# A change to a kernel

A Trainium2 kernel in Tile for eight cores. Each change is traced through the code before it is run; then its result is given, and at the end why.

## The reference

~~~python
import jax, jax.numpy as jnp
from jax import lax
import numpy as np
D_MODEL = 1024
BATCH = 1
SEQ = 2048
DEPTH = 1
HEAD_DIM = 64
N_HEADS = D_MODEL // HEAD_DIM
N_HEADS_A = N_HEADS // 2
N_KV_A = N_HEADS_A // 4
N_HEADS_B = N_HEADS - N_HEADS_A
N_KV_B = N_HEADS_B // 4
D_FF = 4 * D_MODEL
GRID_W = 64
BLOCK = 128
WINDOW = 128
N_BUCKETS = 32
MAX_DISTANCE = 128
ROPE_THETA = 10000.0
EPS = 1e-6
NEG_INF = -1e30
IN_WIDTHS = (N_HEADS_A * HEAD_DIM, N_KV_A * HEAD_DIM, N_KV_A * HEAD_DIM,
             N_HEADS_B * HEAD_DIM, N_KV_B * HEAD_DIM, N_KV_B * HEAD_DIM)
IN_TOTAL = sum(IN_WIDTHS)
kernel_name = "hybrid_axial_global_window_sink_encoder"
def rmsnorm(x, g):
    xf = x.astype(jnp.float32)
    y = xf * lax.rsqrt(jnp.mean(xf * xf, axis=-1, keepdims=True) + EPS)
    return (y * g.astype(jnp.float32)).astype(x.dtype)
def _rope_half(x, ang):
    cos = jnp.cos(ang).astype(x.dtype)
    sin = jnp.sin(ang).astype(x.dtype)
    x1, x2 = jnp.split(x, 2, axis=-1)
    return jnp.concatenate([x1 * cos - x2 * sin, x2 * cos + x1 * sin], axis=-1)
def axial_rope(x, row, col):
    half = HEAD_DIM // 2
    nf = half // 2
    freqs = ROPE_THETA ** (-jnp.arange(nf, dtype=jnp.float32) / nf)
    ang_r = row.astype(jnp.float32)[:, None] * freqs[None, :]
    ang_c = col.astype(jnp.float32)[:, None] * freqs[None, :]
    return jnp.concatenate([_rope_half(x[..., :half], ang_r),
                            _rope_half(x[..., half:], ang_c)], axis=-1)
def t5_bucket(rel):
    nb = N_BUCKETS // 2
    ret = (rel > 0).astype(jnp.int32) * nb
    n = jnp.abs(rel)
    max_exact = nb // 2
    nf = jnp.maximum(n, 1).astype(jnp.float32)
    large = max_exact + (jnp.log(nf / max_exact) / np.float32(np.log(MAX_DISTANCE / max_exact))
                         * (nb - max_exact)).astype(jnp.int32)
    large = jnp.minimum(large, nb - 1)
    return ret + jnp.where(n < max_exact, n, large)
def global_axial_gqa(q, k, v, gq, gk):
    bsz, s_len = q.shape[0], q.shape[1]
    rows = s_len // GRID_W
    row = jnp.repeat(jnp.arange(rows, dtype=jnp.int32), GRID_W)
    col = jnp.tile(jnp.arange(GRID_W, dtype=jnp.int32), rows)
    q = rmsnorm(q, gq).transpose(0, 2, 1, 3)
    k = rmsnorm(k, gk).transpose(0, 2, 1, 3)
    v = v.transpose(0, 2, 1, 3)
    q = axial_rope(q, row, col)
    k = axial_rope(k, row, col)
    grp = N_HEADS_A // N_KV_A
    nblk = s_len // BLOCK
    qb = jnp.moveaxis(q.reshape(bsz, N_KV_A, grp, nblk, BLOCK, HEAD_DIM), 3, 0)
    scale = HEAD_DIM ** -0.5
    def one_block(qblk):
        s = jnp.einsum('bkgqd,bksd->bkgqs', qblk, k).astype(jnp.float32) * scale
        p = jax.nn.softmax(s, axis=-1).astype(v.dtype)
        return jnp.einsum('bkgqs,bksd->bkgqd', p, v)
    o = lax.map(one_block, qb)
    return o.transpose(1, 0, 4, 2, 3, 5).reshape(bsz, s_len, N_HEADS_A * HEAD_DIM)
def window_sink_gqa(q, k, v, sink, rel_table):
    bsz, s_len = q.shape[0], q.shape[1]
    grp = N_HEADS_B // N_KV_B
    nblk = s_len // BLOCK
    span = 3 * BLOCK
    qb = jnp.moveaxis(q.transpose(0, 2, 1, 3).reshape(bsz, N_KV_B, grp, nblk, BLOCK, HEAD_DIM), 3, 0)
    pad = ((0, 0), (0, 0), (BLOCK, BLOCK), (0, 0))
    kp = jnp.pad(k.transpose(0, 2, 1, 3), pad)
    vp = jnp.pad(v.transpose(0, 2, 1, 3), pad)
    a = jnp.arange(BLOCK, dtype=jnp.int32)
    c = jnp.arange(span, dtype=jnp.int32)
    rel = c[None, :] - BLOCK - a[:, None]
    band = jnp.abs(rel) <= WINDOW
    bias = rel_table[t5_bucket(rel)]
    bias = bias.transpose(2, 0, 1).reshape(N_KV_B, grp, BLOCK, span).astype(jnp.float32)
    sink_l = sink.reshape(N_KV_B, grp, 1).astype(jnp.float32)
    scale = HEAD_DIM ** -0.5
    def one_block(args):
        qblk, n = args
        start = n * BLOCK
        kblk = lax.dynamic_slice_in_dim(kp, start, span, axis=2)
        vblk = lax.dynamic_slice_in_dim(vp, start, span, axis=2)
        kpos = start - BLOCK + c
        valid = band & ((kpos >= 0) & (kpos < s_len))[None, :]
        s = jnp.einsum('bkgqd,bksd->bkgqs', qblk, kblk).astype(jnp.float32) * scale + bias
        s = jnp.where(valid, s, NEG_INF)
        m = jnp.maximum(jnp.max(s, axis=-1), sink_l)
        p = jnp.exp(s - m[..., None])
        denom = jnp.sum(p, axis=-1) + jnp.exp(sink_l - m)
        w = (p / denom[..., None]).astype(vblk.dtype)
        return jnp.einsum('bkgqs,bksd->bkgqd', w, vblk)
    o = lax.map(one_block, (qb, jnp.arange(nblk, dtype=jnp.int32)))
    return o.transpose(1, 0, 4, 2, 3, 5).reshape(bsz, s_len, N_HEADS_B * HEAD_DIM)
def setup_float32(seed: int = 0) -> dict:
    key = jax.random.key(0)
    ks = jax.random.split(key, 16)
    f32 = jnp.float32
    def gain(k, shape):
        return 1.0 + 0.02 * jax.random.normal(k, shape, f32)
    return {
        "x": jax.random.normal(ks[0], (BATCH, SEQ, D_MODEL), f32),
        "w_in": jax.random.normal(ks[1], (DEPTH, D_MODEL, IN_TOTAL), f32) * D_MODEL ** -0.5,
        "w_o": jax.random.normal(ks[2], (DEPTH, D_MODEL, D_MODEL), f32) * D_MODEL ** -0.5,
        "g_pre_mix": gain(ks[3], (DEPTH, D_MODEL)),
        "g_post_mix": gain(ks[4], (DEPTH, D_MODEL)),
        "q_norm_a": gain(ks[5], (DEPTH, HEAD_DIM)),
        "k_norm_a": gain(ks[6], (DEPTH, HEAD_DIM)),
        "sink_b": 0.5 * jax.random.normal(ks[7], (DEPTH, N_HEADS_B), f32),
        "rel_bias": 0.5 * jax.random.normal(ks[8], (N_BUCKETS, N_HEADS_B), f32),
        "g_pre_ffn": gain(ks[9], (DEPTH, D_MODEL)),
        "w_ffn_up": jax.random.normal(ks[10], (DEPTH, D_MODEL, D_FF), f32) * D_MODEL ** -0.5,
        "w_ffn_down": jax.random.normal(ks[11], (DEPTH, D_FF, D_MODEL), f32) * D_FF ** -0.5,
        "g_post_ffn": gain(ks[12], (DEPTH, D_MODEL)),
    }
def reference_float32(x, w_in, w_o, g_pre_mix, g_post_mix, q_norm_a, k_norm_a, sink_b, rel_bias,
              g_pre_ffn, w_ffn_up, w_ffn_down, g_post_ffn):
    bsz, s_len, _ = x.shape
    split_idx = [int(i) for i in np.cumsum(IN_WIDTHS)[:-1]]
    for l in range(DEPTH):
        h = rmsnorm(x, g_pre_mix[l])
        proj = h @ w_in[l]
        qa, ka, va, qb, kb, vb = jnp.split(proj, split_idx, axis=-1)
        qa = qa.reshape(bsz, s_len, N_HEADS_A, HEAD_DIM)
        ka = ka.reshape(bsz, s_len, N_KV_A, HEAD_DIM)
        va = va.reshape(bsz, s_len, N_KV_A, HEAD_DIM)
        qb = qb.reshape(bsz, s_len, N_HEADS_B, HEAD_DIM)
        kb = kb.reshape(bsz, s_len, N_KV_B, HEAD_DIM)
        vb = vb.reshape(bsz, s_len, N_KV_B, HEAD_DIM)
        out_a = global_axial_gqa(qa, ka, va, q_norm_a[l], k_norm_a[l])
        out_b = window_sink_gqa(qb, kb, vb, sink_b[l], rel_bias)
        mix = jnp.concatenate([out_a, out_b], axis=-1) @ w_o[l]
        x = x + rmsnorm(mix, g_post_mix[l])
        h = rmsnorm(x, g_pre_ffn[l])
        u = jax.nn.relu(h @ w_ffn_up[l])
        f = (u * u) @ w_ffn_down[l]
        x = x + rmsnorm(f, g_post_ffn[l])
    return x
_drawn_inputs = setup_float32
def setup_float32(seed=0):
    import zlib
    import numpy as np
    out = dict(_drawn_inputs(seed))
    spreads = {}
    factors = {'g_post_mix': 10.369,
     'q_norm_a': 8.0,
     'k_norm_a': 8.0,
     'sink_b': 64.0,
     'g_pre_ffn': 37.899,
     'g_post_ffn': 59.894}
    for name, (base, spread) in spreads.items():
        noise = np.random.default_rng([zlib.crc32(name.encode()), seed]).standard_normal(out[name].shape)
        drawn = base * np.exp(spread * noise) if base else spread * noise
        out[name] = __import__('jax').numpy.asarray(drawn.astype(out[name].dtype))
    for name, factor in factors.items():
        out[name] = (out[name] * factor).astype(out[name].dtype)
    return out
def setup_inputs():
    return {k: jnp.asarray(v).astype(jnp.bfloat16) for k, v in setup_float32(0).items()}
def reference(**inputs):
    out = reference_float32(**{k: v.astype(jnp.float32) for k, v in inputs.items()})
    return jax.tree.map(lambda v: v.astype(jnp.bfloat16), out)
~~~

## The kernel

This version passes the check below.

~~~python
import numpy as np
import ml_dtypes
import concourse.bass as bass
import concourse.tile as tile
from concourse import mybir
from concourse.libnrt import PhysicalAddress
from concourse.replica_groups import get_dma_mask_from_physical, logical_to_physical_core_id
F32 = mybir.dt.float32
BF = mybir.dt.bfloat16
FH = mybir.dt.float16
AF = mybir.ActivationFunctionType
OP = mybir.AluOpType
AX = mybir.AxisListType
GROUPS = [list(range(8))]
EPS = 1e-6
NEG = -1e30
KSC = 256.0
TWO_KSC = float(np.array([KSC, KSC], np.float16).view(np.float32)[0])
WD_FREE = 2
def input_shard_spec():
    return {"x": (None, ("core_a", "core_b", "hbm"), None)}
def _rope_tables():
    freqs = 10000.0 ** (-np.arange(16, dtype=np.float64) / 16)
    s = np.arange(2048)
    ar = (s // 64)[:, None] * freqs[None, :]
    ac = (s % 64)[:, None] * freqs[None, :]
    c = np.concatenate([np.cos(ar), np.cos(ar), np.cos(ac), np.cos(ac)], 1)
    sn = np.concatenate([-np.sin(ar), np.sin(ar), -np.sin(ac), np.sin(ac)], 1)
    return np.stack([c, sn], 1).astype(np.float32)
def _bucket_onehot():
    e = np.zeros((33, 512), np.float32)
    i = np.arange(512)
    rel = i - 255
    n = np.abs(rel)
    nf = np.maximum(n, 1).astype(np.float32)
    large = 8 + (np.log(nf / np.float32(8)) / np.float32(np.log(16.0)) * 8).astype(np.int32)
    large = np.minimum(large, 15)
    b = (rel > 0) * 16 + np.where(n < 8, n, large)
    inb = n <= 128
    e[b[inb], i[inb]] = 1.0
    e[32, ~inb] = NEG
    return np.ascontiguousarray(e[:, ::-1]).astype(ml_dtypes.bfloat16)
def _edge_masks():
    m = np.zeros((8, 128, 2), np.float32)
    m[0, :, 0] = NEG
    m[7, :, 1] = NEG
    return m
KB = 1024
def kernel(tc, ins, outs):
    nc = tc.nc
    V, A, G, T, SY = nc.vector, nc.scalar, nc.gpsimd, nc.tensor, nc.sync
    out = outs[0]
    rope_d = nc.inline_tensor(_rope_tables(), name="rope_tab")
    oneh_d = nc.inline_tensor(_bucket_onehot(), name="bucket_oh")
    edge_d = nc.inline_tensor(_edge_masks(), name="edge_mask")
    vt_d = nc.dram_tensor("vt_scratch", [8, 512], BF)
    pid = nc.gpsimd.partition_id()
    with tc.sbuf_pool(name="pers", bufs=1) as pp, \
            tc.psum_pool(name="ps_s", bufs=1) as pss, \
            tc.psum_pool(name="ps_t", bufs=3) as pst, \
            tc.psum_pool(name="ps_v", bufs=1) as psv, \
            tc.sbuf_pool(name="work", bufs=2) as wk, \
            tc.sbuf_pool(name="map", bufs=1) as xp:
        cursor = [0]
        def xt(shape, dt, name, bufs=1, at=None):
            size = int(np.prod(shape[1:])) * (4 if dt == F32 else 2)
            size = (size + 31) // 32 * 32
            if at is None:
                at = cursor[0]
                cursor[0] += size * bufs
            return xp.tile(shape, dt, name=name, offset=at, bufs=bufs)
        turn = [0]
        def stile(slot=None):
            if slot is None:
                slot = turn[0]
                turn[0] = 1 - slot
            return pss.tile([128, 2, 512], F32, name=f"s{slot}", tag=f"s{slot}")
        def ttile(shape, dt=F32, name="t"):
            return pst.tile(shape, dt, name=name, tag="st")
        A.preload_act_table_set("natural_log_exp_and_others")
        x = pp.tile([128, 2, 1024], BF, name="x")
        idh = pp.tile([128, 128], FH, name="idh")
        idb = pp.tile([128, 128], BF, name="idb")
        flip = pp.tile([128, 128], BF, name="flip")
        idm = pp.tile([128, 128], BF, name="idm")
        gpm = pp.tile([128, 1024], BF, name="gpm")
        gff = pp.tile([128, 1024], BF, name="gff")
        gpf = pp.tile([128, 1024], BF, name="gpf")
        snk = pp.tile([128, 8], BF, name="snk")
        snkp = pp.tile([128, 4, 2], F32, name="snkp")
        nsnkp = pp.tile([128, 4, 2], F32, name="nsnkp")
        two = pp.tile([128, 1], F32, name="two")
        eps = pp.tile([128, 1], F32, name="eps")
        x1 = [pp.tile([128, 1024], F32, name=f"x1_{t}") for t in range(2)]
        u2 = [pp.tile([128, 32, 128], BF, name=f"u2_{t}") for t in range(2)]
        h2T = [pp.tile([128, 8, 128], BF, name=f"h2T_{t}") for t in range(2)]
        evA = xt([128, 8, 772], FH, "evA")
        QA0 = [xt([128, 4, 128], FH, f"QA0_{t}") for t in range(2)]
        QA1 = [xt([128, 4, 128], FH, f"QA1_{t}") for t in range(2)]
        Qb = [xt([128, 4, 128], BF, f"Qb_{t}") for t in range(2)]
        Mx = [xt([128, 4, 128], BF, f"Mx_{t}") for t in range(2)]
        stgB = xt([128, 2, 2, 128], BF, "stgB")
        hal = [xt([128, 2, 128], BF, f"hal{i}") for i in range(2)]
        BT = xt([128, 8, 5, 128], BF, "BT")
        att = [xt([128, 1024], BF, f"att_{t}") for t in range(2)]
        wo = xt([128, 8, 1024], BF, "wo")
        pbase = cursor[0]
        cursor[0] += 5 * KB + 3 * KB + 3 * KB
        ATT_END = cursor[0]
        def ptile(name="p"):
            return xp.tile([128, 512], BF, name=name, offset=pbase, bufs=5, tag="p")
        def petile(name="pe"):
            return xp.tile([128, 2, 384], BF, name=name, offset=pbase + 5 * KB, bufs=2, tag="pe")
        def pTtile(name="pT"):
            return xp.tile([128, 2, 3, 128], BF, name=name, offset=pbase + 8 * KB, bufs=2, tag="pT")
        win = xt([128, 8, 1536], BF, "win")
        xT = [xt([128, 8, 128], FH, f"xT{t}") for t in range(2)]
        g8 = xt([8, 128], BF, "g8")
        g8T = xt([128, 8], F32, "g8T")
        dg = [xt([128, 128], FH, f"dg{t}") for t in range(2)]
        stgV = xt([128, 260], FH, "stgV")
        stgK = xt([128, 256], FH, "stgK")
        rope = xt([128, 2, 2, 64], F32, "rope")
        gq = xt([128, 64], BF, "gq")
        gk = xt([128, 64], BF, "gk")
        gqs = xt([128, 64], BF, "gqs")
        gks = xt([128, 64], BF, "gks")
        edge = xt([128, 2], F32, "edge")
        oneh = xt([33, 512], BF, "oneh")
        taug = xt([33, 8], BF, "taug")
        taup = xt([33, 8], BF, "taup")
        vts = xt([8, 512], BF, "vts")
        warm = xt([128, 512], BF, "warm")
        junk = xt([128, 2, 1024], BF, "junk")
        CQ = xt([128, 2, 64], F32, "CQ")
        SQ = xt([128, 2, 8, 64], F32, "SQ")
        CK = xt([128, 2, 64], F32, "CK")
        SK = xt([128, 2, 2, 64], F32, "SK")
        kr = xt([128, 2, 128], FH, "kr")
        kvb = xt([128, 2, 256], BF, "kvb")
        qbr = xt([128, 2, 4, 2, 64], BF, "qbr")
        qr = xt([128, 2, 4, 2, 64], FH, "qr")
        q1 = xt([128, 512], F32, "q1")
        sqf = xt([128, 2, 512], F32, "sqf")
        raf = xt([128, 2, 512], F32, "raf")
        rbf = xt([128, 2, 512], F32, "rbf")
        sqk = xt([128, 2, 128], F32, "sqk")
        rak = xt([128, 2, 128], F32, "rak")
        rbk = xt([128, 2, 128], F32, "rbk")
        ss = xt([128, 2], F32, "ss")
        rx = xt([128, 2], F32, "rx")
        EARLY_END = cursor[0]
        EN = mybir.EngineType
        order = tc.manual_schedule(engines={EN.PE, EN.Pool, EN.DVE, EN.Activation, EN.SP})
        order.__enter__()
        xin = ins["x"][0].rearrange("(t p) d -> p t d", p=128)
        wv = ins["w_in"][0].rearrange("(k p) f -> p k f", p=128)
        SY.dma_start(out=x[:, 0, :], in_=xin[:, 0, :])
        SY.dma_start(out=g8[:], in_=ins["g_pre_mix"][0].rearrange("(k p) -> k p", p=128))
        SY.dma_start(out=x[:, 1, :], in_=xin[:, 1, :])
        SY.dma_start(out=taug[0:32, :], in_=ins["rel_bias"][:, :])
        SY.dma_start(out=oneh[:], in_=oneh_d[:, :])
        for k in (0, 4):
            SY.dma_start(out=win[:, k:k + 4, 0:256], in_=wv[:, k:k + 4, 512:768])
        SY.dma_start(out=gk[:], in_=ins["k_norm_a"][0].partition_broadcast(128))
        SY.dma_start(out=gq[:], in_=ins["q_norm_a"][0].partition_broadcast(128))
        SY.dma_start(out=win[:, :, 512:1024], in_=wv[:, :, 0:512])
        SY.dma_start(out=win[:, :, 256:512], in_=wv[:, :, 1280:1536])
        def make_ident(dst, base, step, fill=1.0):
            G.memset(dst[:], 0.0)
            G.affine_select(out=dst[:], in_=dst[:], compare_op=OP.not_equal, fill=fill,
                            base=base, pattern=[[step, 128]], channel_multiplier=1)
        make_ident(idh, 0, -1)
        make_ident(idb, 0, -1)
        V.memset(warm[:], 0.0)
        V.memset(eps[:], EPS)
        V.memset(taug[32:33, :], 1.0)
        V.memset(two[:].bitcast(FH), KSC)
        A.copy(evA[64:128, :, 0:256].bitcast(F32), two[64:128].unsqueeze(2).to_broadcast([64, 8, 128]))
        V.memset(evA[0:64, :, 256:512].bitcast(F32), TWO_KSC)
        V.memset(stgV[:].bitcast(BF), 1.0)
        G.dma_start(out=rope[:], in_=rope_d[bass.ds(pid * 256, 256), :, :].rearrange("(t p) a d -> p t a d", p=128))
        G.dma_start(out=edge[:], in_=edge_d[bass.ds(pid, 1), :, :].rearrange("o p a -> (o p) a"))
        G.dma_start(out=snk[:], in_=ins["sink_b"][0].partition_broadcast(128))
        make_ident(flip, -127, 1)
        def clear(t):
            G.memset(QA0[t][64:128], 0.0)
            G.memset(QA1[t][0:64], 0.0)
            G.memset(Mx[t][:], 0.0)
        def warm_up(n):
            wps = ttile([128, 512], name="wps")
            for i in range(n):
                T.matmul(wps[:], lhsT=warm[:, 0:128], rhs=warm[:], start=True, stop=True)
        def rstd(dst, ssq, n):
            A.activation(dst, ssq, AF.Ln, bias=eps[:], scale=1.0 / n)
            A.activation(dst, dst, AF.Exp, scale=-0.5)
        exch = tc.collective(replica_groups=GROUPS, shared_outs=[hal[0][:], hal[1][:], evA[:]], sems=3)
        cc = exch.__enter__()
        G.tensor_copy(taup[:].rearrange("k (g s) -> k g s", s=2), taug[:].rearrange("k (s g) -> k g s", s=2))
        warm_up(8)
        A.activation(junk[:, 0], x[:, 0, :], AF.Square, accum_out=ss[:, 0:1])
        V.scalar_tensor_tensor(out=junk[:, 1], in0=x[:, 1, :], scalar=1.0, in1=x[:, 1, :], op0=OP.mult, op1=OP.mult,
                               accum_out=ss[:, 1:2])
        pg = ttile([128, 8], BF, name="pg")
        T.transpose(pg[:], g8[:], idb[0:8, 0:8])
        warm_up(3)
        for t in range(2):
            rstd(rx[:, t:t + 1], ss[:, t:t + 1], 1024)
            V.tensor_scalar(dg[t][:], idh[:], rx[:, t:t + 1], None, OP.mult)
        V.tensor_copy(g8T[:], pg[:])
        def bias_rows():
            pvt = ttile([8, 512])
            T.matmul(pvt[:], lhsT=taup[:], rhs=oneh[:], start=True, stop=True)
            A.copy(vts[:], pvt[:])
            SY.dma_start(out=vt_d[:, :], in_=vts[:])
            SY.dma_start(out=win[:, 0:4, 1024:1536], in_=wv[:, 0:4, 768:1280])
        def load_bias(E, h):
            return (E.dma_start(out=BT[:, h:h + 4, 1:3, :],
                                in_=bass.AP(vt_d, h * 512 + 1, [[1, 128], [512, 4], [1, 256]])),
                    E.dma_start(out=BT[:, h:h + 4, 4, :],
                                in_=bass.AP(vt_d, h * 512 + 257, [[1, 128], [512, 4], [1, 128]])))
        for t in range(2):
            for hf in range(2):
                pt = ttile([128, 4, 128])
                for k in range(4):
                    kk = hf * 4 + k
                    T.matmul(pt[:, k, :], lhsT=x[:, t, kk * 128:(kk + 1) * 128], rhs=dg[t][:], start=True, stop=True)
                V.tensor_tensor(xT[t][:, hf * 4:hf * 4 + 4, :], pt[:],
                                g8T[:, hf * 4:hf * 4 + 4].unsqueeze(2).to_broadcast([128, 4, 128]), OP.mult)
            if t == 0:
                bias_rows()
        def proj(ps, c0, w):
            for t, k in [(t, k) for t in range(2) for k in range(8)]:
                T.matmul(ps[:, t, 0:w], lhsT=xT[t][:, k, :], rhs=win[:, k, c0:c0 + w], start=k == 0, stop=k == 7)
        def proj1(ps, t, c0, ks):
            for k in ks:
                T.matmul(ps, lhsT=xT[t][:, k, :], rhs=win[:, k, c0:c0 + 512], start=k == 0, stop=k == 7)
        def swap_g(dst, g):
            for b in range(2):
                G.tensor_copy(dst[:].rearrange("p (a b c) -> p a b c", b=2, c=16)[:, :, b, :],
                              g[:].rearrange("p (a b c) -> p a b c", b=2, c=16)[:, :, 1 - b, :])
        swap_g(gks, gk)
        G.tensor_tensor(CK[:], rope[:, :, 0, :], gk[:].unsqueeze(1).to_broadcast([128, 2, 64]), OP.mult)
        for h in range(2):
            G.tensor_tensor(SK[:, :, h, :], rope[:, :, 1, :], gks[:].unsqueeze(1).to_broadcast([128, 2, 64]), OP.mult)
        swap_g(gqs, gq)
        G.tensor_scalar_mul(gq[:], gq[:], 0.125)
        G.tensor_scalar_mul(gqs[:], gqs[:], 0.125)
        G.tensor_tensor(CQ[:], rope[:, :, 0, :], gq[:].unsqueeze(1).to_broadcast([128, 2, 64]), OP.mult)
        def sin_q(t):
            G.tensor_tensor(SQ[:, t], rope[:, t, 1, :].unsqueeze(1).to_broadcast([128, 8, 64]),
                            gqs[:].unsqueeze(1).to_broadcast([128, 8, 64]), OP.mult)
        sin_q(0)
        pka = ttile([128, 2, 128])
        proj(pka, 0, 128)
        A.activation(sqk[:], pka[:], AF.Square)
        warm_up(2)
        psq0 = psv.tile([128, 512], F32, name="psq0", tag="pv")
        proj1(psq0[:], 0, 512, range(8))
        ms = wk.tile([128, 4], F32, name="msk")
        V.tensor_reduce(ms[:], sqk[:].rearrange("p t (h d) -> p (t h) d", d=64), AX.X, OP.add)
        rsk = wk.tile([128, 4], F32, name="rsk")
        rstd(rsk[:], ms[:], 64)
        V.tensor_tensor(rak[:].rearrange("p t (h d) -> p t h d", d=64), pka[:].rearrange("p t (h d) -> p t h d", d=64),
                        CK[:].unsqueeze(2).to_broadcast([128, 2, 2, 64]), OP.mult)
        for b in range(2):
            V.tensor_tensor(rbk[:].rearrange("p t (g b c) -> p t g b c", b=2, c=16)[:, :, :, b, :],
                            pka[:].rearrange("p t (g b c) -> p t g b c", b=2, c=16)[:, :, :, 1 - b, :],
                            SK[:].rearrange("p t h (a b c) -> p t (h a) b c", b=2, c=16)[:, :, :, b, :], OP.mult)
        V.tensor_tensor(rak[:], rak[:], rbk[:], OP.add)
        V.tensor_tensor(kr[:].rearrange("p t (h d) -> p (t h) d", d=64), rak[:].rearrange("p t (h d) -> p (t h) d", d=64),
                        rsk[:].unsqueeze(2).to_broadcast([128, 4, 64]), OP.mult)
        pk = ttile([128, 2, 128], FH)
        for t in range(2):
            T.transpose(pk[:, t, :], kr[:, t, :], idh[:])
        staged = A.copy(stgK[:], pk[:].rearrange("p t c -> p (t c)"))
        A.activation(sqf[:, 0], psq0[:], AF.Square)
        iA = 0
        for s in range(2):
            lo = s * 64
            iA += cc.remote_dma_broadcast_einops(evA[lo:lo + 64, :, s * 256:(s + 1) * 256], stgK[lo:lo + 64],
                                                 remote_sem=cc.sems[1], repeat="R p f -> S p R f")
        def after(inst, dep):
            tc.add_manual_dep(inst.ins, dep.ins.name,
                              mybir.DependencyInfo(mybir.DependencyClass.Sync, mybir.DependencyReason.DATA),
                              reason="bulk load behind the gather")
        after(SY.dma_start(out=win[:, 4:8, 1024:1536], in_=wv[:, 4:8, 768:1280]), staged)
        load_bias(SY, 0)
        ps = stile()
        proj(ps, 128, 384)
        def left_edge(h):
            V.tensor_scalar(BT[:, h:h + 4, 3, :], BT[:, h:h + 4, 4, :], edge[:, 0:1], None, OP.add)
        ms = [wk.tile([128, 8], F32, name="ms") for t in range(2)]
        rs = [wk.tile([128, 8], F32, name="rs") for t in range(2)]
        def rope_q(E, t, q, between=None):
            E.tensor_tensor(raf[:, t].rearrange("p (h d) -> p h d", d=64), q.rearrange("p (h d) -> p h d", d=64),
                            CQ[:, t].unsqueeze(1).to_broadcast([128, 8, 64]), OP.mult)
            for b in range(2):
                E.tensor_tensor(rbf[:, t].rearrange("p (g b c) -> p g b c", b=2, c=16)[:, :, b, :],
                                q.rearrange("p (g b c) -> p g b c", b=2, c=16)[:, :, 1 - b, :],
                                SQ[:, t].rearrange("p h (a b c) -> p (h a) b c", b=2, c=16)[:, :, b, :], OP.mult)
            if between:
                between()
            E.tensor_tensor(raf[:, t], raf[:, t], rbf[:, t], OP.add)
        def norm_q(E, t):
            E.tensor_tensor(qr[:, t].rearrange("p g s d -> p s g d"),
                            raf[:, t].rearrange("p (s g d) -> p s g d", s=2, d=64),
                            rs[t][:].rearrange("p (s g) -> p s g", s=2).unsqueeze(3).to_broadcast([128, 2, 4, 64]),
                            OP.mult)
        def qa_place(t, gs, copy):
            pq = ttile([128, len(gs), 128], FH)
            for g in gs:
                T.transpose(pq[:, g - gs[0], :], qr[:, t, g].rearrange("p s d -> p (s d)"), idh[:])
            copy(QA0[t][0:64, gs[0]:gs[-1] + 1, :], pq[0:64])
            copy(QA1[t][64:128, gs[0]:gs[-1] + 1, :], pq[64:128])
        def qb_place(t):
            pq = ttile([128, 4, 128], BF)
            for g in range(4):
                T.transpose(pq[:, g, :], qbr[:, t, g].rearrange("p s d -> p (s d)"), idb[:])
            A.copy(Qb[t][:], pq[:])
        def qb_scale(t, ps):
            A.activation(qbr[:, t].rearrange("p g s d -> p s g d"),
                         ps.rearrange("p (s g d) -> p s g d", s=2, d=64), AF.Copy, scale=0.125)
        def mean0():
            V.tensor_reduce(ms[0][:], sqf[:, 0].rearrange("p (h d) -> p h d", d=64), AX.X, OP.add)
            rstd(rs[0][:], ms[0][:], 64)
        rope_q(V, 0, psq0[:], mean0)
        norm_q(V, 0)
        A.copy(kvb[:], ps[:, :, 128:384])
        A.copy(stgV[:].bitcast(BF).rearrange("p (t s d) -> p t s d", s=2, d=65)[:, :, :, 0:64],
               ps[:, :, 0:128].rearrange("p t (s d) -> p t s d", d=64))
        psb0, psq1 = stile()[:, 0, :], stile()[:, 0, :]
        proj1(psb0, 0, 1024, range(4))
        pk = ttile([128, 2, 2, 128])
        for t in range(2):
            T.matmul(pk[:, 1 - t, 0, :], lhsT=kvb[:, t, 0:128], rhs=flip[:], start=True, stop=True)
        for t in range(2):
            T.matmul(pk[:, 1 - t, 1, :], lhsT=flip[:], rhs=kvb[:, t, 128:256], start=True, stop=True)
        edges = A.copy(stgB[:], pk[:])
        for d in load_bias(SY, 4):
            after(d, edges)
        G.tensor_copy(snkp[:], snk[:].rearrange("p (s g) -> p g s", s=2))
        G.tensor_scalar_mul(nsnkp[:], snkp[:], -1.0)
        make_ident(idm, 0, -1, -1.0 / KSC)
        clear(0)
        clear(1)
        for arm in tc.SwitchCoreId([mybir.EngineType.Pool]):
            rank = arm.logical % 8
            phys = [logical_to_physical_core_id(arm.logical - rank + r, arm.node_id_4) for r in range(8)]
            for side, peer in ((0, (rank + 1) % 8), (1, (rank + 7) % 8)):
                pa = PhysicalAddress.from_phys(phys[peer])
                cc.remote_dma(hal[side][:], stgB[:, side], remote_sem=cc.sems[0], pid=pa.pnc, routing_id=pa.rid,
                              dma_engine_mask=get_dma_mask_from_physical(phys[rank], phys[peer]))
        for arm in tc.SwitchCoreId([mybir.EngineType.Pool]):
            rank = arm.logical % 8
            phys = [logical_to_physical_core_id(arm.logical - rank + r, arm.node_id_4) for r in range(8)]
            total = sum(bin(get_dma_mask_from_physical(phys[p], phys[rank])).count("1")
                        for p in ((rank + 1) % 8, (rank + 7) % 8))
            cc.wait_inc(cc.sems[0], total, acquire=[hal[0][:], hal[1][:]], expected_ns=3000)
        iV = cc.remote_dma_broadcast_einops(evA[:, :, 512:772], stgV[:], remote_sem=cc.sems[2], repeat="R p f -> S p R f")
        cc.wait_inc(cc.sems[1], iA, acquire=[evA[:, :, 0:512]])
        arrived = cc.wait_inc(cc.sems[2], iV, acquire=[evA[:, :, 512:772]])
        exch.__exit__(None, None, None)
        sin_q(1)
        qa_place(0, (0, 1), V.tensor_copy)
        qa_place(0, (2, 3), A.copy)
        proj1(psq1, 1, 512, range(4))
        sq8 = sqf[:, 1].rearrange("p (h d) -> p h d", d=64)
        def second_q():
            A.copy(q1[:], psq1)
            rope_q(G, 1, q1[:])
            G.tensor_tensor(sqf[:, 1], q1[:], q1[:], OP.mult)
            w = 32
            while w:
                G.tensor_tensor(sq8[:, :, 0:w], sq8[:, :, 0:w], sq8[:, :, w:2 * w], OP.add)
                w //= 2
        def norm1():
            rstd(rs[1][:], sq8[:, :, 0], 64)
            norm_q(G, 1)
        late = []
        def late_qb(n):
            if not late:
                late.append(psv.tile([128, 512], F32, name="psb1", tag="pv"))
            for k in range(len(late) - 1, len(late) - 1 + n):
                proj1(late[0][:], 1, 1024, (k,))
                late.append(k)
            if len(late) == 9:
                qb_scale(1, late[0][:])
        def kv_b(blk):
            return hal[0] if blk == 0 else hal[1] if blk == 3 else stgB[:, 2 - blk]
        after(SY.dma_start(out=wo[:], in_=ins["w_o"][0].rearrange("(k p) f -> p k f", p=128)), arrived)
        after(SY.dma_start(out=gpm[:], in_=ins["g_post_mix"][0].partition_broadcast(128)), arrived)
        after(SY.dma_start(out=gff[:], in_=ins["g_pre_ffn"][0].partition_broadcast(128)), arrived)
        evA_bf = evA[:].bitcast(BF)
        def v_of(kt, s):
            c = 512 + (kt % 2) * 130 + s * 65
            return evA_bf[:, kt // 2, c:c + 65]
        bst = {}
        def b_front(t, g, slot=None):
            if g == 0:
                bst[t] = (wk.tile([128, 8, 64], F32, name="bo", bufs=1),
                          wk.tile([128, 4, 2], F32, name="nmb"), wk.tile([128, 4, 2], F32, name="dnb"))
            pv, nm, dn = bst[t]
            sb = stile(slot)
            own, far = (slice(0, 256), slice(256, 384)) if t == 0 else (slice(128, 384), slice(0, 128))
            if t == 0:
                for s in range(2):
                    T.matmul(sb[:, s, 0:384], lhsT=idb[:], rhs=BT[:, g * 2 + s, 1:4, :],
                             start=True, stop=False, skip_group_check=True)
            for s in range(2):
                lo = s * 64
                T.matmul(sb[:, s, own], lhsT=Qb[t][lo:lo + 64, g, :], rhs=stgB[lo:lo + 64, :, 0, :],
                         start=t == 1, stop=t == 1, skip_group_check=True)
            for s in range(2):
                lo = s * 64
                T.matmul(sb[:, s, far], lhsT=Qb[t][lo:lo + 64, g, :], rhs=hal[t][lo:lo + 64, 0, :],
                         start=t == 1, stop=True, skip_group_check=True)
            mx = wk.tile([128, 2], F32, name="mxb")
            if t == 0:
                V.tensor_reduce(mx[:], sb[:, :, 0:384], AX.X, OP.max)
                V.scalar_tensor_tensor(out=nm[:, g, :], in0=mx[:], scalar=-1.0, in1=nsnkp[:, g, :],
                                       op0=OP.mult, op1=OP.min)
            else:
                sf = [sb[:, s, 0:384].rearrange("p (b c) -> p b c", b=3) for s in range(2)]
                for s in range(2):
                    V.tensor_tensor_reduce(out=sf[s], in0=sf[s], in1=BT[:, g * 2 + s, 0:5:2, :], scale=1.0,
                                           scalar=snkp[:, g, s:s + 1], op0=OP.add, op1=OP.max,
                                           accum_out=mx[:, s:s + 1])
                V.tensor_scalar(nm[:, g, :], mx[:], -1.0, None, OP.mult)
            pe = petile()
            for s in range(2):
                A.activation(pe[:, s, :], sb[:, s, 0:384], AF.Exp, bias=nm[:, g, s:s + 1],
                             accum_out=dn[:, g, s:s + 1])
            bst[t, g] = pe
            if g == 3:
                es = wk.tile([128, 4, 2], F32, name="esb")
                G.tensor_tensor(es[:], snkp[:], nm[:], OP.add)
                A.activation(es[:], es[:], AF.Exp)
                G.tensor_tensor(dn[:], dn[:], es[:], OP.add)
        def b_turn(t, g):
            pe = bst[t, g]
            pt = ttile([128, 2, 3, 128], BF)
            for s in range(2):
                for b in range(3):
                    T.transpose(pt[:, s, b, :], pe[:, s, b * 128:(b + 1) * 128], idb[:])
            pT = pTtile()
            (V.tensor_copy if t else A.copy)(pT[:], pt[:])
            bst[t, g] = pT
        def b_pv(t, g):
            bo, nm, dn = bst[t]
            pT = bst[t, g]
            pv = ttile([128, 2, 64])
            for s in range(2):
                for b in range(3):
                    T.matmul(pv[:, s, :], lhsT=pT[:, s, b, :], rhs=kv_b(t + 2 - b)[:, 1, s * 64:(s + 1) * 64],
                             start=(s == 0 and b == 0), stop=(s == 1 and b == 2), skip_group_check=True)
            (V.tensor_copy if t else A.copy)(bo[:, g * 2:g * 2 + 2, :], pv[:])
            if g < 3:
                return
            rec = wk.tile([128, 8], F32, name="recb")
            V.reciprocal(rec[:], dn[:].rearrange("p g s -> p (g s)"))
            for s in range(2):
                G.tensor_tensor(att[t][:, 512 + s * 256:768 + s * 256].rearrange("p (g d) -> p g d", d=64),
                                bo[:].rearrange("p (g s) d -> p g s d", s=2)[:, :, s, :],
                                rec[:].rearrange("p (g s) -> p g s", s=2)[:, :, s].unsqueeze(2).to_broadcast([128, 4, 64]),
                                OP.mult)
        mxs = {}
        def s_chunk(t, u, i, single=False, slot=None):
            if i == 0:
                mxs[t, u] = wk.tile([128, 2, 2, 4], F32, name="mxc")
            mxc = mxs[t, u]
            gi, c = divmod(i, 4)
            g = u * 2 + gi
            if single:
                sp = [psv.tile([128, 512], F32, name="sv", tag="pv")[:], ttile([128, 512])[:]]
            else:
                both = stile(slot)
                sp = [both[:, 1 - s, :] for s in range(2)]
            T.matmul(sp[0], lhsT=QA0[t][0:64, g, :], rhs=evA[0:64, 2 * c:2 * c + 2, 0:256],
                     start=True, stop=True)
            T.matmul(sp[1], lhsT=QA1[t][64:128, g, :], rhs=evA[64:128, 2 * c:2 * c + 2, 256:512],
                     start=True, stop=True)
            if single:
                for s in range(2):
                    V.tensor_reduce(mxc[:, gi, 1 - s, c:c + 1], sp[s], AX.X, OP.max)
            else:
                V.tensor_reduce(mxc[:, gi, :, c:c + 1], both[:], AX.X, OP.max)
            if i < 7:
                return
            gs = slice(u * 2, u * 2 + 2)
            V.tensor_reduce(Mx[t][:, gs, 0:65:64], mxc[:], AX.X, OP.max)
        def s_place(t, u):
            gs = slice(u * 2, u * 2 + 2)
            pr = ttile([128, 2, 128])
            for gi in range(2):
                T.matmul(pr[:, gi, :], lhsT=Mx[t][:, u * 2 + gi, :], rhs=idm[:], start=True, stop=True)
            A.copy(QA0[t][64:65, gs, :], pr[64:65])
            A.copy(QA1[t][0:1, gs, :], pr[0:1])
        ps_ = {}
        def st_step(t, u, kt):
            gs = slice(u * 2, u * 2 + 2)
            st = ttile([128, 512])
            r, b = kt // 2, (kt % 2) * 128
            T.matmul(st[:, 0:256], lhsT=evA[:, r, b:b + 128], rhs=QA0[t][:, gs, :],
                     start=True, stop=True)
            T.matmul(st[:, 256:512], lhsT=evA[:, r, 256 + b:384 + b], rhs=QA1[t][:, gs, :],
                     start=True, stop=True)
            p = ptile()
            A.activation(p[:], st[:], AF.Exp)
            ps_[t, u, kt] = p
        def pv_step(t, u, kt):
            if kt == 0:
                ps_[t, u] = psv.tile([128, 4, 65], F32, name="pva", tag="pv")
            pv, p = ps_[t, u], ps_[t, u, kt]
            for j in range(4):
                T.matmul(pv[:, j, :], lhsT=p[:, j * 128:(j + 1) * 128], rhs=v_of(kt, j // 2),
                         start=(kt == 0 and j == 0), stop=(kt == 15 and j == 3), skip_group_check=True)
            if kt < 15:
                return
            gs = slice(u * 2, u * 2 + 2)
            rec = wk.tile([128, 2, 2], F32, name="reca")
            V.reciprocal(rec[:], pv[:].rearrange("p (s g) d -> p s g d", s=2)[:, :, :, 64])
            V.tensor_tensor(att[t][:, 0:512].rearrange("p (s g d) -> p s g d", s=2, d=64)[:, :, gs, :],
                            pv[:].rearrange("p (s g) d -> p s g d", s=2)[:, :, :, 0:64],
                            rec[:].unsqueeze(3).to_broadcast([128, 2, 2, 64]), OP.mult)
        LAG = 3
        def soft(unit, extra):
            for kt in range(16 + LAG):
                if kt < 16:
                    st_step(*unit, kt)
                for e in extra.get(kt, ()):
                    e()
                if kt >= LAG:
                    pv_step(*unit, kt - LAG)
        def plan(*parts):
            d = {}
            for kt, fn, *args in parts:
                d.setdefault(kt, []).append(lambda fn=fn, args=args: fn(*args))
            return d
        mixs = {}
        def mix_turn(t, half):
            if t not in mixs:
                mixs[t] = wk.tile([128, 8, 128], BF, name="aT", bufs=1)
            aT = mixs[t]
            pt = ttile([128, 4, 128], BF)
            for k in range(4):
                T.transpose(pt[:, k, :], att[t][:, (half * 4 + k) * 128:(half * 4 + k + 1) * 128], idb[:])
            V.tensor_copy(aT[:, half * 4:half * 4 + 4, :], pt[:])
        def mix_mm(t, ks):
            if ks[0] == 4:
                mixs[t, 0] = stile(0 if t == 0 else 1)
            aT, ps = mixs[t], mixs[t, 0]
            for k in ks:
                for n in range(2):
                    T.matmul(ps[:, n, :], lhsT=aT[:, k, :], rhs=wo[:, k, n * 512:(n + 1) * 512],
                             start=k == 4, stop=k == 3)
        def mix_norm(t):
            psf_ = mixs[t, 0][:].rearrange("p n c -> p (n c)")
            jk = wk.tile([128, 1024], BF, name="jk", bufs=1)
            s2 = wk.tile([128, 1], F32, name="s2")
            A.activation(jk[:], psf_, AF.Square, accum_out=s2[:])
            rs = wk.tile([128, 1], F32, name="rs1")
            rstd(rs[:], s2[:], 1024)
            tmp = wk.tile([128, 1024], F32, name="tmp", bufs=1)
            V.scalar_tensor_tensor(out=tmp[:], in0=psf_, scalar=rs[:], in1=gpm[:], op0=OP.mult, op1=OP.mult)
            V.tensor_tensor(x1[t][:], tmp[:], x[:, t, :], OP.add)
        def mix_norm2(t):
            jk2 = wk.tile([128, 1024], BF, name="jk", bufs=1)
            s3 = wk.tile([128, 1], F32, name="s3")
            if t == 0:
                V.scalar_tensor_tensor(out=jk2[:], in0=x1[t][:], scalar=1.0, in1=x1[t][:], op0=OP.mult, op1=OP.mult,
                                       accum_out=s3[:])
            else:
                A.activation(jk2[:], x1[t][:], AF.Square, accum_out=s3[:])
            rs2 = wk.tile([128, 1], F32, name="rs2")
            rstd(rs2[:], s3[:], 1024)
            mixs[t, 1] = h2 = wk.tile([128, 1024], BF, name="h2", bufs=1)
            V.scalar_tensor_tensor(out=h2[:], in0=x1[t][:], scalar=rs2[:], in1=gff[:], op0=OP.mult, op1=OP.mult)
        def mix_h2T(t):
            h2 = mixs[t, 1]
            pt = ttile([128, 8, 128], BF)
            for k in range(8):
                T.transpose(pt[:, k, :], h2[:, k * 128:(k + 1) * 128], idb[:])
            V.tensor_copy(h2T[t][:], pt[:])
        ups = {}
        def up_piece(t, q, f, slot=None):
            if f == 0:
                ups[t, q] = stile(slot)
            ps = ups[t, q]
            ff = q * 8 + f
            for k in range(8):
                T.matmul(ps[:, f // 4, (f % 4) * 128:(f % 4 + 1) * 128],
                         lhsT=wup[ff // 4][:, k, (f % 4) * 128:(f % 4 + 1) * 128], rhs=h2T[t][:, k, :],
                         start=k == 0, stop=k == 7)
            if f == 7:
                r = wk.tile([128, 8, 128], BF, name="r")
                A.activation(r[:], ps[:].rearrange("p a (f c) -> p (a f) c", f=4), AF.Relu)
                V.tensor_tensor(u2[t][:, q * 8:(q + 1) * 8, :], r[:], r[:], OP.mult)
        def up_block(t, q, slot=None):
            for f in range(8):
                up_piece(t, q, f, slot)
        def ffn_down(t, between=None):
            if t == 0:
                ps = stile()
                parts = [(0, ps[:, 0, :]), (512, ps[:, 1, :])]
                order = [(n, ff) for ff in range(32) for n in range(2)]
            else:
                last = psv.tile([128, 512], F32, name="last", tag="pv")
                parts = [(0, stile()[:, 0, :]), (512, stile()[:, 0, 0:256]), (768, last[:, 0:256])]
                order = [(n, ff) for n in range(3) for ff in range(32)]
            for i, (n, ff) in enumerate(order):
                if i == 48 and between:
                    between()
                c, ps = parts[n]
                T.matmul(ps, lhsT=u2[t][:, ff, :], rhs=wdn[ff // 4][:, ff % 4, c:c + ps.shape[-1]],
                         start=ff == 0, stop=ff == 31)
            return parts
        def tail(t, parts):
            fg = [wk.tile([128, 512], F32, name=f"fg{n}", bufs=1) for n in range(2)]
            jk = wk.tile([128, 1024], BF, name="jk", bufs=1)
            s2 = [wk.tile([128, 1], F32, name=f"s2t{n}") for n in range(len(parts))]
            for n, (c, ps) in enumerate(parts):
                w = ps.shape[-1]
                A.activation(jk[:, c:c + w], ps, AF.Square, accum_out=s2[n][:])
                V.tensor_tensor(fg[c // 512][:, c % 512:c % 512 + w], ps, gpf[:, c:c + w], OP.mult)
            sm = s2[0]
            for n in range(1, len(parts)):
                nxt = wk.tile([128, 1], F32, name=f"sm{n}")
                G.tensor_tensor(nxt[:], sm[:], s2[n][:], OP.add)
                sm = nxt
            rs = wk.tile([128, 1], F32, name="rs1")
            rstd(rs[:], sm[:], 1024)
            o = [wk.tile([128, 512], BF, name=f"o{n}") for n in range(2)]
            for n in range(2):
                V.scalar_tensor_tensor(out=o[n][:], in0=fg[n][:], scalar=rs[:],
                                       in1=x1[t][:, n * 512:(n + 1) * 512], op0=OP.mult, op1=OP.add)
            return o
        wdv = ins["w_ffn_down"][0].rearrange("(f p) d -> p f d", p=128)
        s_chunk(0, 0, 0, True)
        proj1(psb0, 0, 1024, range(4, 8))
        qb_scale(0, psb0)
        left_edge(0)
        s_chunk(0, 0, 1, True)
        qb_place(0)
        s_chunk(0, 0, 2, True)
        proj1(psq1, 1, 512, range(4, 8))
        second_q()
        b_front(0, 0)
        b_front(0, 1)
        left_edge(4)
        s_chunk(0, 0, 3, True)
        b_turn(0, 0)
        b_front(0, 2)
        b_turn(0, 1)
        b_pv(0, 0)
        s_chunk(0, 0, 4, True)
        b_front(0, 3)
        s_chunk(0, 0, 5, False, 1)
        b_turn(0, 2)
        b_pv(0, 1)
        late_qb(3)
        s_chunk(0, 0, 6, False, 1)
        s_chunk(0, 0, 7, False, 0)
        late_qb(2)
        b_turn(0, 3)
        norm1()
        late_qb(3)
        turn[0] = 1
        s_chunk(0, 1, 0)
        s_place(0, 0)
        b_pv(0, 2)
        s_chunk(0, 1, 1)
        b_pv(0, 3)
        G.tensor_scalar(BT[:, :, 0, :], BT[:, :, 1, :], edge[:, 1:2], None, OP.add)
        order.__exit__(None, None, None)
        order = tc.manual_schedule(engines={EN.PE, EN.Pool})
        order.__enter__()
        soft((0, 0), plan((2, qa_place, 1, (0, 1, 2, 3), A.copy), (9, qb_place, 1), *[(2 * j - 3, s_chunk, 0, 1, j) for j in range(2, 8)],
                          (13, s_chunk, 1, 0, 0), (15, s_chunk, 1, 0, 1), (17, s_place, 0, 1)))
        wuv = ins["w_ffn_up"][0].rearrange("(k p) f -> p k f", p=128)
        wup = []
        for q in range(8):
            w = xt([128, 8, 512], BF, f"wup{q}", at=ATT_END + q * 8 * KB)
            after(SY.dma_start(out=w[:], in_=wuv[:, :, q * 512:(q + 1) * 512]), arrived)
            wup.append(w)
        after(SY.dma_start(out=gpf[:], in_=ins["g_post_ffn"][0].partition_broadcast(128)), arrived)
        soft((0, 1), plan(*[(2 * j - 3, s_chunk, 1, 0, j) for j in range(2, 8)], (12, mix_turn, 0, 1),
                          (13, s_chunk, 1, 1, 0), (15, s_chunk, 1, 1, 1), (17, s_place, 1, 0)))
        soft((1, 0), plan((0, s_chunk, 1, 1, 2, False, 0), (1, mix_turn, 0, 0),
                          *[(2 * j - 5, s_chunk, 1, 1, j, False, 1) for j in range(3, 8)],
                          (2, mix_mm, 0, (4, 5)), (4, mix_mm, 0, (6, 7)), (6, mix_mm, 0, (0, 1)),
                          (8, mix_mm, 0, (2, 3)), (9, mix_norm, 0), (13, s_place, 1, 1), (14, mix_norm2, 0)))
        soft((1, 1), plan((5, mix_h2T, 0),
                          *[(k, b_front, 1, g, 1) for g, k in enumerate((2, 6, 9, 12))],
                          *[(k, b_turn, 1, g) for g, k in enumerate((6, 9, 12, 15))],
                          *[(k, b_pv, 1, g) for g, k in enumerate((8, 11, 14, 17))],
                          *[(f + 6, up_piece, 0, 0, f, 0) for f in range(8)],
                          *[(f + 14, up_piece, 0, 1, f, 0) for f in range(5)]))
        up_piece(0, 1, 5)
        up_piece(0, 1, 6)
        mix_turn(1, 1)
        mix_turn(1, 0)
        up_piece(0, 1, 7)
        mix_mm(1, (4, 5, 6, 7, 0, 1, 2, 3))
        mix_norm(1)
        mix_norm2(1)
        turn[0] = 0
        wdn = []
        for c in range(8):
            at = ATT_END + 64 * KB + c * 8 * KB if c < WD_FREE else (c - WD_FREE) * 8 * KB
            w = xt([128, 4, 1024], BF, f"wdn{c}", at=at)
            after(SY.dma_start(out=w[:], in_=wdv[:, c * 4:(c + 1) * 4, :]), arrived)
            wdn.append(w)
        for q in (2, 3):
            up_block(0, q)
        o0 = tail(0, ffn_down(0, lambda: mix_h2T(1)))
        for q in range(4):
            up_block(1, q)
        o1 = tail(1, ffn_down(1))
        order.__exit__(None, None, None)
        SIDES = (range(1, 4), range(4, 8))
        recv = [[[xt([128, len(rs_), 512], BF, f"recv{t}{n}{i}", at=ATT_END + t * 16 * KB + n * 8 * KB + i * 3 * KB)
                  for i, rs_ in enumerate(SIDES)] for n in range(2)] for t in range(2)]
        ov = out[0].rearrange("(r t p) (n c) -> t n p r c", t=2, p=128, n=2)
        bufs = [b[:] for rt in recv for rn in rt for b in rn]
        with tc.collective(replica_groups=GROUPS, shared_outs=bufs, sems=8) as cc:
            for t, o in enumerate((o0, o1)):
                for arm in tc.SwitchCoreId([EN.Pool]):
                    rank = arm.logical % 8
                    phys = [logical_to_physical_core_id(arm.logical - rank + r, arm.node_id_4) for r in range(8)]
                    masks = [get_dma_mask_from_physical(p, phys[0]) for p in phys]
                    if rank:
                        pa = PhysicalAddress.from_phys(phys[0])
                        i = int(rank >= 4)
                        for n in range(2):
                            cc.remote_dma(recv[t][n][i][:, rank - SIDES[i][0], :], o[n][:],
                                          remote_sem=cc.sems[4 * t + 2 * n + i],
                                          pid=pa.pnc, routing_id=pa.rid, dma_engine_mask=masks[rank])
                    else:
                        if t == 0:
                            cc.wait_entry_barrier(synchronizes=bufs)
                        for n in range(2):
                            for i, rs_ in enumerate(SIDES):
                                cc.wait_inc(cc.sems[4 * t + 2 * n + i], sum(bin(masks[r]).count("1") for r in rs_),
                                            acquire=[recv[t][n][i][:]])
                for arm in tc.SwitchCoreId([EN.SP]):
                    if arm.logical % 8 == 0:
                        for n in range(2):
                            SY.dma_start(out=ov[t, n][:, 0, :], in_=o[n][:])
                        for n in range(2):
                            SY.dma_start(out=ov[t, n][:, 1:4], in_=recv[t][n][0][:])
                            SY.dma_start(out=ov[t, n][:, 4:8], in_=recv[t][n][1][:])
~~~

## The check

Each version is built for the chip and then run in the instruction-level simulator with its race detector on. The run must end, and the outputs must be finite and agree with the reference within bounds. A version can fail by a data race, a semaphore race, a deadlock, NaN or inf, wrong values, a read of memory that it has not written, or a refusal by the build. The simulator fills memory that was never written with NaN and refuses most reads of bytes that still belong to an earlier tile. Tile gives a tile its slot at its first write; tiles of one tag take their slots in the order in which the code first writes them, while other ready work may be reordered; a deadlock over slots is found when the kernel is built.

## Change 1, to the kernel above

~~~diff
--- before.py
+++ after.py
@@ -149,6 +149,8 @@
         rbk = xt([128, 2, 128], F32, "rbk")
         ss = xt([128, 2], F32, "ss")
         rx = xt([128, 2], F32, "rx")
+        QN = xt([128, 1, 128], FH, "QN")
+        half = [xt([128, 512], F32, f"half{i}") for i in range(2)]
         EARLY_END = cursor[0]
         EN = mybir.EngineType
         order = tc.manual_schedule(engines={EN.PE, EN.Pool, EN.DVE, EN.Activation, EN.SP})
@@ -273,8 +275,8 @@
         pk = ttile([128, 2, 128], FH)
         for t in range(2):
             T.transpose(pk[:, t, :], kr[:, t, :], idh[:])
+        A.activation(sqf[:, 0], psq0[:], AF.Square)
         staged = A.copy(stgK[:], pk[:].rearrange("p t c -> p (t c)"))
-        A.activation(sqf[:, 0], psq0[:], AF.Square)
         iA = 0
         for s in range(2):
             lo = s * 64
@@ -313,6 +315,7 @@
                 T.transpose(pq[:, g - gs[0], :], qr[:, t, g].rearrange("p s d -> p (s d)"), idh[:])
             copy(QA0[t][0:64, gs[0]:gs[-1] + 1, :], pq[0:64])
             copy(QA1[t][64:128, gs[0]:gs[-1] + 1, :], pq[64:128])
+            return pq
         def qb_place(t):
             pq = ttile([128, 4, 128], BF)
             for g in range(4):
@@ -362,7 +365,9 @@
         arrived = cc.wait_inc(cc.sems[2], iV, acquire=[evA[:, :, 512:772]])
         exch.__exit__(None, None, None)
         sin_q(1)
-        qa_place(0, (0, 1), V.tensor_copy)
+        pq = qa_place(0, (0, 1), V.tensor_copy)
+        A.activation(QN[0:64], pq[0:64, 0:1], AF.Copy, scale=-1.0)
+        A.activation(QN[64:128], pq[64:128, 0:1], AF.Copy, scale=-1.0)
         qa_place(0, (2, 3), A.copy)
         proj1(psq1, 1, 512, range(4))
         sq8 = sqf[:, 1].rearrange("p (h d) -> p h d", d=64)
@@ -466,7 +471,7 @@
                                 OP.mult)
         mxs = {}
         def s_chunk(t, u, i, single=False, slot=None):
-            if i == 0:
+            if (t, u) not in mxs:
                 mxs[t, u] = wk.tile([128, 2, 2, 4], F32, name="mxc")
             mxc = mxs[t, u]
             gi, c = divmod(i, 4)
@@ -487,8 +492,29 @@
                 V.tensor_reduce(mxc[:, gi, :, c:c + 1], both[:], AX.X, OP.max)
             if i < 7:
                 return
-            gs = slice(u * 2, u * 2 + 2)
-            V.tensor_reduce(Mx[t][:, gs, 0:65:64], mxc[:], AX.X, OP.max)
+            s_max(t, u)
+        def s_pair(t, u, gi, i):
+            if (t, u) not in mxs:
+                mxs[t, u] = wk.tile([128, 2, 2, 4], F32, name="mxc")
+                G.memset(mxs[t, u][:], -3.0e38)
+            mxc = mxs[t, u]
+            g = u * 2 + gi
+            tiles = []
+            for s, lo, Q in ((0, 0, QA0), (1, 64, QA1)):
+                a, b = ttile([128, 512]), psv.tile([128, 512], F32, name="sv", tag="pv")
+                K = [evA[lo:lo + 64, c * 2:c * 2 + 2, s * 256:(s + 1) * 256] for c in (2 * i, 2 * i + 1)]
+                T.matmul(a[:], lhsT=Q[t][lo:lo + 64, g, :], rhs=K[0], start=True, stop=False)
+                T.matmul(a[:], lhsT=QN[lo:lo + 64, g, :], rhs=K[1], start=False, stop=True)
+                T.matmul(b[:], lhsT=Q[t][lo:lo + 64, g, :], rhs=K[1], start=True, stop=True)
+                A.activation(half[s][:], a[:], AF.Relu)
+                tiles.append(b)
+            for s in range(2):
+                V.tensor_tensor_reduce(out=half[s][:], in0=tiles[s][:], in1=half[s][:], scale=1.0, scalar=-3.0e38,
+                                       op0=OP.add, op1=OP.max, accum_out=mxc[:, gi, s, i:i + 1])
+            if gi == 1 and i == 1:
+                s_max(t, u)
+        def s_max(t, u):
+            V.tensor_reduce(Mx[t][:, u * 2:u * 2 + 2, 0:65:64], mxs[t, u][:], AX.X, OP.max)
         def s_place(t, u):
             gs = slice(u * 2, u * 2 + 2)
             pr = ttile([128, 2, 128])
@@ -636,26 +662,24 @@
                                        in1=x1[t][:, n * 512:(n + 1) * 512], op0=OP.mult, op1=OP.add)
             return o
         wdv = ins["w_ffn_down"][0].rearrange("(f p) d -> p f d", p=128)
-        s_chunk(0, 0, 0, True)
+        s_pair(0, 0, 0, 0)
         proj1(psb0, 0, 1024, range(4, 8))
         qb_scale(0, psb0)
         left_edge(0)
-        s_chunk(0, 0, 1, True)
+        s_pair(0, 0, 0, 1)
         qb_place(0)
-        s_chunk(0, 0, 2, True)
         proj1(psq1, 1, 512, range(4, 8))
         second_q()
         b_front(0, 0)
         b_front(0, 1)
         left_edge(4)
-        s_chunk(0, 0, 3, True)
+        s_chunk(0, 0, 4, True)
         b_turn(0, 0)
         b_front(0, 2)
         b_turn(0, 1)
         b_pv(0, 0)
-        s_chunk(0, 0, 4, True)
+        s_chunk(0, 0, 5, True)
         b_front(0, 3)
-        s_chunk(0, 0, 5, False, 1)
         b_turn(0, 2)
         b_pv(0, 1)
         late_qb(3)
~~~

### Trace

1. The diff, hunk by hunk.
 - Map pool: `QN` [128,1,128] FH and two `half` [128,512] F32, before `EARLY_END`.
 - The ACT `Square` of `psq0` into `sqf[:, 0]` moves ahead of the `stgK` copy.
 - `qa_place` returns `pq` (tag "st"). Two ACT copies with scale -1 fill `QN`.
 - `s_chunk` creates `mxc` when the key is absent, and its final reduce becomes `s_max`.
 - New `s_pair`: tags "st" and "pv", `half`, `QN`, a Pool memset, and cells of `mxc`.
 - Call order: chunks 0–3 of (0,0) become `s_pair(0,0,0,0)` and `s_pair(0,0,0,1)`. Chunk 4 moves up, and chunk 5 becomes single.

2. Space. The growth is 256 + 2·2048 = 4352 bytes. From `ATT_END` the early tiles sum as follows: `win` 24576, `xT` 4096, then `g8` through `warm` 6560, `junk` 4096, `CQ` to `SK` 6144, `kr`, `kvb`, `qbr`, `qr` and `q1` 7680, the three [128,2,512] F32 tiles 12288, the three [128,2,128] tiles 3072, `ss` and `rx` 64. That is 68576, and 72928 with the new tiles. The later `wup` and `wdn0..1` reach `ATT_END` + 80 KiB = 81920, so the high mark does not move. `wdn0` covers `half`, but it is a tile of the same pool and waits for the release.

3. ACT swap. Could `Square` of `psq0` wait on something behind it? It needs `proj1(psq0[:], 0, 512, range(8))`, which PE issues before the `pk` transposes. Those transposes need `kr`, which needs `rstd(rsk[:], ...)`, earlier on ACT. No cycle appears, and `stgK` is only delayed.

4. `QN`. `pq[0:64, 0:1]` is [64,1,128] and `QN[0:64]` has the same shape. PSUM fp16 is read by ACT at an aligned start, which the Trainium skill's PSUM page allows for any dtype. Both halves are written before `s_pair`. The index used is `QN[lo:lo + 64, g, :]` with g = 0·2 + 0 = 0 in both calls, within size 1. DVE and ACT both read this `pq` bank; Tile serializes same-bank accesses of two engines. Negation in fp16 is exact.

5. Arithmetic of a pair. For i=0 the chunks are c=0,1; for i=1 they are c=2,3; each K is [64,2,256], 512 columns. `a` gets Q·K0 with start=True, then −Q·K1 with start=False, giving Q·K0−Q·K1. `b` gets Q·K1. Relu(a)+b is max(Q·K0, Q·K1), and `accum_out` with OP.max reduces it. The group in `a` is alone in its bank, so no other start clears its bits. The DVE instruction has one PSUM input, `tiles[s]`, and one SBUF input, `half[s]`, both from partition 0.

6. Slots. "pv" has one buffer, and two are written per pair. Does the second wait for ever? PE order: a0, a0, b0, a1, a1, b1. b1 needs b0 released, which needs the DVE reduce for s=0. That reduce needs b0 and `half[0]`, hence the first Relu, which needs a0. All of these come before b1 on their own queues, and DVE has nothing from s=1 ahead of its s=0 reduce. It closes without a cycle. "st" has three buffers and a pair takes two, each freed by its Relu. Before them, `psq0` was the "pv" holder, and its last readers are in `rope_q(V, 0, ...)`, earlier.

7. `mxc` initial bytes. `G.memset(mxs[t, u][:], -3.0e38)` covers all 16 cells. Pairs write gi=0, cells 0 and 1; cells 2 and 3 keep -3e38, harmless under max. `s_chunk` with i=4..7 writes gi=1, c=0..3, and i=7 calls `s_max`. The condition `gi == 1 and i == 1` never holds here, so `s_max` runs once. For other units `(t, u) not in mxs` is true at i=0, as before.

8. Call order. `b_front` still takes slots 1,0,1,0. Chunk 5 as single uses "pv" and "st" before `late_qb(3)` takes "pv", and chunk 6 keeps slot 1 explicitly. That order is consistent.

9. Which cell holds which head? The single path of `s_chunk` computes `sp[0]` from `QA0` and writes `mxc[:, gi, 1 - s, c:c + 1]`, so s=0 lands at index 1. The other path has `sp = [both[:, 1 - s, :] for s in range(2)]`, again index 1 for `QA0`. `s_max` writes `Mx[t][:, ..., 0:65:64]`: index 0 to column 0, index 1 to column 64. `s_place` then copies `pr[64:65]` into `QA0[t][64:65]` and `pr[0:1]` into `QA1[t][0:1]`. Index 1 must therefore hold the maximum of `QA0`.

10. `s_pair` runs `for s, lo, Q in ((0, 0, QA0), (1, 64, QA1))` and writes `accum_out=mxc[:, gi, s, i:i + 1]`. The maximum of `QA0` goes to index 0, that of `QA1` to index 1. For unit (0,0), gi=0, the two heads get each other's maximum subtracted. gi=1 is still right.

11. Does softmax forgive a wrong shift? In exact arithmetic yes, since `v_of` carries a column of ones for the denominator. The limit is the range of `A.activation(p[:], st[:], AF.Exp)`. `q_norm_a` and `k_norm_a` are about 8, so |q| and |k| are near 64, and a score is about 64·64/8 = 512 times a cosine of spread 1/8: spread 64. The maximum over 2048 keys is near 200 to 220, with a Gumbel scale near 17. The difference of two independent such maxima is about logistic with scale 17, so |difference| above 88 has a chance near 1%.

12. There are 128 queries on each of eight cores, 1024 pairs, so about ten exceed 88. In one head exp overflows to inf; `V.reciprocal` of the inf sum gives 0, and inf·0 is NaN. In the partner head every term underflows towards 0, so 0·inf can appear too. Differences below 88 are harmless, so finite wrong values are the less likely face.

13. Weighing. The slots, bytes and group flags close; the swapped index in `accum_out` is certain on every schedule. The forecast is inf in `p` for some queries of `QA0[0]` or `QA1[0]`, g=0, turning into NaN in `att[0]` and on to the output.

Verdict before the run: it produces NaN or inf (chance of passing: 4 in 100).

### Result

The version produced NaN or inf.

~~~text
concourse.bass_interp.WorkerFailure: Worker process crashed during simulation: 2 (exit code 1), 4 (exit code 1), 6 (exit code 1)
Worker 2 raised bass_rust.NonfiniteError: dt.float32@t_2348_set:[[512, 128], [1, 512]]_acted has 1 nonfinite elements, 0.00152587890625%
(The other workers' errors are in this exception's `raised`, and on stderr.)
~~~

## Trying a fix

Step 10 found this: `s_pair` puts the `QA0` maximum at index 0 and the `QA1` maximum at index 1. The one nonfinite value in the float32 [128, 512] tile `t` (1 of 65536) is likely the overflow of `Exp` on `st`. The index must be `1 - s`.

~~~diff
--- before.py
+++ after.py
@@ -511,5 +511,5 @@
             for s in range(2):
                 V.tensor_tensor_reduce(out=half[s][:], in0=tiles[s][:], in1=half[s][:], scale=1.0, scalar=-3.0e38,
-                                       op0=OP.add, op1=OP.max, accum_out=mxc[:, gi, s, i:i + 1])
+                                       op0=OP.add, op1=OP.max, accum_out=mxc[:, gi, 1 - s, i:i + 1])
             if gi == 1 and i == 1:
                 s_max(t, u)
~~~

With `1 - s` the pair fills the same head index as both paths of `s_chunk`, so `s_place` hands each head its own maximum and `Exp` stays in range. The patch adds no instruction, byte or slot. The remaining risk is a fault that the stop at `Exp` hid, such as a later tile over the bytes of `half`, `QN` or the memset `mxc`. Tile's tracked dependencies cover these, so passing is likely. Chance of passing: 93 in 100.

The patched version passed the check.

The pass confirms that the swapped index was the fault: no other line was changed, and the overflow is gone. The patch cures it and gives up nothing; `s_pair`, `QN`, the moved `Square` and the new call order all stay. `s_pair` has one `accum_out`, so no second place needs mending. The run tested the hunks together and proves none alone, and the patched version was not run on a chip.

## Why change 1 failed

The rule comes from the code: the shift that a head subtracts must be close to its own maximum, or `A.activation(p[:], st[:], AF.Exp)` can have a large positive argument, or only arguments so negative that the whole row underflows. Before the change both paths of `s_chunk` stored the `QA0` maximum at index 1, which is where the reduce into `Mx` (now in `s_max`) and `s_place` expect it, and that kept every head on its own maximum.

On a chip the swap would do harm too: the wrong shift is in the data, and no simulator rule enters. The Trainium skill's ScalarE activation page says exp overflows far positive; what those rows would then hold is not run.

The trace in hindsight. Steps 9 and 10 decided it, by following index 1 from `mxc` through `Mx` to `QA0` and finding `s_pair` writing index `s`. Step 11 turned the swap into an overflow; its estimate, a logistic of scale 17, gives about 1.1% of 1024 pairs, near eleven, which is compatible with three crashed workers; only worker 2's error is printed.

The failing run and the patched version together settle that the swap makes a value overflow for these inputs, which step 11 could only estimate. The NaN after `V.reciprocal` in step 12 is not run, since the checker stopped at the activation's own result. The patched version's pass supports the closings on slots, space and the `start=False` group.

To carry over. When a second routine writes the per-head maxima that an existing softmax reads, trace each head's cell through every reordering to the operand it shifts, and compare with the old writer's index. Then check whether the spread of the scores lets a wrong shift overflow exp or underflow a whole row.
